# A change to a kernel

A Trainium2 kernel in Tile for eight cores. Each change is traced through the code before it is run; then its result is given, and at the end why.

## The inputs

From the reference program:

~~~python
D_MODEL = 4096
BATCH = 1
SEQ = 256
DEPTH = 1
CHUNK = 64
PLE_DIM = 256
N_Q_HEADS = 32
N_KV_HEADS = 4
GROUP = N_Q_HEADS // N_KV_HEADS
HEAD_DIM = 64
D_ATTN = N_Q_HEADS * HEAD_DIM
D_KV = N_KV_HEADS * HEAD_DIM
WINDOW = 128
WINDOW_CHUNKS = WINDOW // CHUNK
D_CONV = D_MODEL // 2
CONV_WIDTH = 31
N_BRANCHES = 2
RMS_EPS = 1e-6
LN_EPS = 1e-5
D_IN = 3 * D_CONV + 2 * D_ATTN + 2 * D_KV
kernel_name = "hybrid_conformer_conv_swa_sink_block"
_drawn_inputs = setup_float32
def setup_float32(seed: int = 0) -> dict:
    key = jax.random.key(0)
    ks = jax.random.split(key, 19)
    def nrm(k, shape, scale):
        return jax.random.normal(k, shape, jnp.float32) * scale
    return {
        "x": nrm(ks[0], (BATCH, SEQ, D_MODEL), 1.0),
        "p": nrm(ks[1], (DEPTH, BATCH, SEQ, PLE_DIM), 1.0),
        "w_in": nrm(ks[2], (DEPTH, D_MODEL, D_IN), D_MODEL ** -0.5),
        "b_in": nrm(ks[3], (DEPTH, D_IN), 0.02),
        "conv_w": nrm(ks[4], (DEPTH, CONV_WIDTH, D_CONV), CONV_WIDTH ** -0.5),
        "conv_b": nrm(ks[5], (DEPTH, D_CONV), 0.02),
        "conv_ln_g": 1.0 + nrm(ks[6], (DEPTH, D_CONV), 0.02),
        "conv_ln_b": nrm(ks[7], (DEPTH, D_CONV), 0.02),
        "attn_sinks": nrm(ks[8], (DEPTH, N_Q_HEADS), 1.0),
        "w_conv_out": nrm(ks[9], (DEPTH, D_CONV, D_MODEL), D_CONV ** -0.5),
        "w_attn_out": nrm(ks[10], (DEPTH, D_ATTN, D_MODEL), D_ATTN ** -0.5),
        "w_merge": nrm(ks[11], (DEPTH, D_MODEL, N_BRANCHES * D_MODEL), D_MODEL ** -0.5),
        "b_merge": nrm(ks[12], (DEPTH, N_BRANCHES * D_MODEL), 0.02),
        "w_out": nrm(ks[13], (DEPTH, D_MODEL, D_MODEL), D_MODEL ** -0.5),
        "pre_norm_g": 1.0 + nrm(ks[14], (DEPTH, D_MODEL), 0.02),
        "post_norm_g": 1.0 + nrm(ks[15], (DEPTH, D_MODEL), 0.02),
        "w_ple": nrm(ks[16], (DEPTH, PLE_DIM, D_MODEL), PLE_DIM ** -0.5),
        "w_ple_gate": nrm(ks[17], (DEPTH, D_MODEL, D_MODEL), D_MODEL ** -0.5),
        "ple_norm_g": 1.0 + nrm(ks[18], (DEPTH, D_MODEL), 0.02),
    }
def setup_float32(seed=0):
    import zlib
    import numpy as np
    out = dict(_drawn_inputs(seed))
    spreads = {}
    factors = {'conv_ln_g': 15.259,
     'conv_ln_b': 15.903,
     'attn_sinks': 36.86,
     'b_merge': 8.0,
     'pre_norm_g': 2.871,
     'post_norm_g': 14.498,
     'ple_norm_g': 67.256,
     'b_in': 3.68,
     'conv_b': 6.01}
    for name, (base, spread) in spreads.items():
        noise = np.random.default_rng([zlib.crc32(name.encode()), seed]).standard_normal(out[name].shape)
        drawn = base * np.exp(spread * noise) if base else spread * noise
        out[name] = __import__('jax').numpy.asarray(drawn.astype(out[name].dtype))
    for name, factor in factors.items():
        out[name] = (out[name] * factor).astype(out[name].dtype)
    return out
def setup_inputs():
    return {k: jnp.asarray(v).astype(jnp.bfloat16) for k, v in setup_float32(0).items()}
~~~

## The kernel

This version passes the check below.

~~~python
from concourse import mybir
import concourse.bass as bass
from concourse.masks import make_identity
BF = mybir.dt.bfloat16
F32 = mybir.dt.float32
ALU = mybir.AluOpType
ACTF = mybir.ActivationFunctionType
AX = mybir.AxisListType
C8 = ("core_a", "core_b", "hbm")
def input_shard_spec():
    return {
        "conv_w": (None, None, C8),
        "conv_b": (None, C8),
        "conv_ln_g": (None, C8),
        "conv_ln_b": (None, C8),
        "attn_sinks": (None, C8),
        "w_conv_out": (None, None, C8),
        "w_attn_out": (None, None, C8),
        "w_out": (None, None, C8),
        "post_norm_g": (None, C8),
        "w_ple": (None, None, C8),
        "w_ple_gate": (None, None, C8),
        "ple_norm_g": (None, C8),
    }
def kernel(tc, ins, outs):
    with tc.manual_schedule():
        build(tc, ins, outs)
def build(tc, ins, outs):
    nc = tc.nc
    out = outs[0]
    x_in, w_in = ins["x"][0], ins["w_in"][0]
    b_in, w_merge, b_merge = ins["b_in"][0], ins["w_merge"][0], ins["b_merge"][0]
    V, S, P, T = nc.vector, nc.scalar, nc.gpsimd, nc.tensor
    with tc.sbuf_pool(name="cst", bufs=1) as cst, tc.sbuf_pool(name="wp", bufs=8) as wp, \
            tc.sbuf_pool(name="tp", bufs=4) as tp, tc.psum_pool(name="pa", bufs=5) as pa, \
            tc.psum_pool(name="pm", bufs=3) as pm:
        def const(shape, dt, name, tag=""):
            return cst.tile(shape, dt, name=name, tag=tag or name)
        def tmp(shape=(128, 512), dt=F32, name="t", tag="tmp"):
            return tp.tile(list(shape), dt, name=name, tag=tag)
        def acc():
            return pa.tile([128, 512], F32, name="acc", tag="acc")
        def misc(shape=(128, 512), dt=F32):
            return pm.tile(list(shape), dt, name="misc", tag="misc")
        sem_of = {}
        def collective(shared):
            return tc.collective(replica_groups=[list(range(8))], shared_outs=[t[:] for t in shared],
                                 sems=len(shared))
        def bcast_on(cc, dst, src, pat="R p f -> S p R f", sem=None):
            sem = sem_of[id(dst)] if sem is None else sem
            inc = cc.remote_dma_broadcast_einops(dst[:], src[:], remote_sem=sem, repeat=pat)
            cc.wait_inc(sem, inc, acquire=[dst[:]])
        def run(n, body, hooks):
            for i in range(n):
                for f in hooks.get(i, ()):
                    f()
                body(i)
        ld = nc.sync.dma_start
        weight_loads = []
        def ldw(out, in_):
            d = ld(out=out, in_=in_)
            weight_loads.append(d.ins)
            if len(weight_loads) > 4:
                tc.add_manual_dep(d.ins, weight_loads[-5].name,
                                  mybir.DependencyInfo(mybir.DependencyClass.Sync, mybir.DependencyReason.DATA),
                                  reason="bound the queued weight traffic")
        xtag = ["tm00", "tm01", "tm10", "tm11"]
        xt, wA = [None] * 4, [None] * 8
        def load_x(c, eng=nc.sync):
            xt[c] = const([128, 2, 512], BF, f"xt{c}", xtag[c])
            eng.dma_start(out=xt[c][:], in_=x_in[:, 512 * c:512 * c + 512].rearrange("(h p) n -> p h n", p=128))
        def load_wA(c):
            wA[c] = wp.tile([128, 4, 3, 256], BF, name="wA", tag="w")
            for g in range(3):
                ldw(out=wA[c][:, :, g, :],
                   in_=w_in[512 * c:512 * c + 512, bass.ds(pid * 256 + 2048 * g, 256)].rearrange(
                       "(k p) n -> p k n", p=128))
        pg_row = const([18, 128], BF, "pg_row")
        load_x(0, nc.scalar)
        S.dma_start(out=pg_row[0:16, :], in_=ins["pre_norm_g"][0][0:2048].rearrange("(k c) -> k c", c=128))
        pid = nc.partition_id()
        xw = const([128, 2, 256], BF, "xw")
        ld(out=xw[:], in_=x_in[:, bass.ds(pid * 256 + 2048, 256)].rearrange("(h p) n -> p h n", p=128))
        ld(out=pg_row[16:18, :], in_=ins["pre_norm_g"][0][bass.ds(pid * 256 + 2048, 256)].rearrange(
            "(k c) -> k c", c=128))
        load_wA(0)
        sums_y, sums_e = ([const([128, 9, 1], F32, f"sums_{n}{h}") for h in range(2)] for n in "ye")
        for t in (*sums_y, *sums_e):
            V.memset(t[:, 8, :], 4096e-6)
        g_st = const([128, 8, 4], F32, "g_st")
        g_conv = const([128, 8, 2, 256], BF, "g_conv", "r8a")
        g_attn = const([128, 8, 2, 256], BF, "g_attn", "r8b")
        g_m = [const([128, 8, 4, 128], BF, f"g_m{h}", f"gm{h}") for h in range(2)]
        xlo = const([128, 16, 256], BF, "xlo", "x0")
        xhi = const([128, 8, 2, 256], BF, "xhi", "x1")
        g_sx = const([128, 8, 2], F32, "g_sx")
        g_kv = const([128, 8, 128], BF, "g_kv")
        def xg(kt):
            return xlo[:, kt, :] if kt < 16 else xhi[:, (kt - 16) // 2, kt % 2, :]
        g_ys = [sums_y[h][:, 0:8, :] for h in range(2)]
        gx = [const([128, 2, 8, 2, 128], BF, f"g_x1{h}") for h in range(2)]
        g_x1 = [[gx[h][:, q] for q in range(2)] for h in range(2)]
        shared = [xhi, g_sx, g_kv, g_st, g_conv, g_attn, *g_m, *g_ys, *g_x1[0], *g_x1[1]]
        with collective(shared) as cc:
            sem_of.update({id(t): s for t, s in zip(shared, cc.sems)})
            def bcast(dst, src, pat="R p f -> S p R f", cc=cc):
                bcast_on(cc, dst, src, pat)
            ident = const([128, 128], BF, "ident")
            make_identity(nc, ident[:])
            ones = const([128, 128], BF, "ones")
            V.memset(ones[:], 1.0)
            ones1 = const([128, 1], F32, "ones1")
            V.memset(ones1[:], 1.0)
            mhalf = const([128, 4], F32, "mhalf")
            V.memset(mhalf[:], -0.5)
            u = const([128, 2, 288], F32, "u", "s0")
            V.memset(u[:, :, 0:30], 0.0)
            mask = const([128, 128], F32, "mask")
            V.memset(mask[:], 0.0)
            V.memset(mask[0:64, 64:128], -1e30)
            pg_ps = misc([128, 18], BF)
            T.transpose(pg_ps[:], pg_row[:], ident[0:18, 0:18])
            pg = const([128, 18], F32, "pg")
            V.tensor_copy(pg[:], pg_ps[:])
            pxw = misc([128, 2, 256], BF)
            for k in range(2):
                for h in range(2):
                    T.transpose(pxw[:, k, 128 * h:128 * h + 128], xw[:, h, 128 * k:128 * k + 128], ident[:])
            vr = const([80, 128], BF, "vr")
            for g in range(4):
                P.dma_start(out=vr[2 * g:2 * g + 2, :],
                            in_=b_in[bass.ds(pid * 256 + 2048 * g, 256)].rearrange("(j c) -> j c", c=128))
            kvo = (pid >> 1) * 64
            for g in range(2):
                P.dma_start(out=vr[8:9, 64 * g:64 * g + 64], in_=b_in[bass.ds(kvo + 8192 + 256 * g, 64)].unsqueeze(0))
            P.dma_start(out=vr[9:11, :], in_=b_in[bass.ds(pid * 256 + 8704, 256)].rearrange("(j c) -> j c", c=128))
            P.dma_start(out=vr[11:73, :], in_=ins["conv_w"][0].rearrange("t (j c) -> (t j) c", c=128))
            for i, nm in enumerate(("conv_b", "conv_ln_g", "conv_ln_b")):
                P.dma_start(out=vr[73 + 2 * i:75 + 2 * i, :], in_=ins[nm][0].rearrange("(j c) -> j c", c=128))
            sink = const([128, 4], BF, "sink")
            P.dma_start(out=sink[:], in_=ins["attn_sinks"][0].partition_broadcast(128))
            ssq = const([128, 2, 4], F32, "ssq")
            accA = [acc() for _ in range(3)]
            def transposes_x(c):
                px = misc([128, 4, 256], BF)
                for k in range(4):
                    for h in range(2):
                        T.transpose(px[:, k, 128 * h:128 * h + 128], xt[c][:, h, 128 * k:128 * k + 128], ident[:])
                for k in range(4):
                    kt = 4 * c + k
                    V.tensor_scalar(xlo[:, kt, :], px[:, k, :], pg[:, kt:kt + 1], None, ALU.mult)
                for h in range(2):
                    junk = tmp((128, 512), BF, "junk", "junk")
                    S.activation(junk[:], xt[c][:, h, :], ACTF.Square, accum_out=ssq[:, h, c:c + 1])
            vc = const([128, 80], F32, "vc")
            vch = const([128, 80], F32, "vch")
            def vectors():
                vr_ps = misc([128, 80], BF)
                T.transpose(vr_ps[:, 0:79], vr[0:79, :], ident[0:79, 0:79])
                V.tensor_copy(vc[:, 0:79], vr_ps[:, 0:79])
                V.tensor_scalar(vch[:, 0:73], vc[:, 0:73], 0.5, None, ALU.mult)
            def mmA(c, k, g):
                kt = 4 * c + k
                for j in range(2):
                    T.matmul(accA[g][:, 256 * j:256 * j + 256], wA[c][:, k, g, 128 * j:128 * j + 128],
                             xg(kt), start=(kt == 0 and j == 0), stop=(kt == 31),
                             skip_group_check=True)
            xgK = wp.tile([128, 32, 128], BF, name="xgK", tag="w")
            own = (pid & 1) * 128
            def own_tokens(half):
                src = xlo[:] if half == 0 else xhi[:].rearrange("p r k t -> p (r k) t")
                V.tensor_copy(xgK[:, 16 * half:16 * half + 16, :], src[:, :, bass.ds(own, 128)])
            xws = const([128, 2, 256], BF, "xws")
            sxw = const([128, 2], F32, "sxw")
            def send_xw():
                for k in range(2):
                    V.tensor_scalar(xws[:, k, :], pxw[:, k, :], pg[:, 16 + k:17 + k], None, ALU.mult)
                bcast(xhi, xws, "R p k t -> S p R k t")
                for h in range(2):
                    junk = tmp((128, 256), BF, "junk", "junk")
                    S.activation(junk[:], xw[:, h, :], ACTF.Square, accum_out=sxw[:, h:h + 1])
                bcast(g_sx, sxw)
            def rsq(dst, src, scale, eps, n):
                t = tmp((128, n), F32, "rs", "sm")
                V.tensor_scalar(t[:], src, scale, eps, ALU.mult, ALU.add)
                P.tensor_tensor(dst, t[:], mhalf[:, 0:n], ALU.pow)
            def rsq4096(dst, parts):
                t = tmp((128, 1), F32, "rs", "sm")
                V.tensor_reduce(t[:], parts, AX.X, ALU.add)
                P.tensor_tensor(dst, t[:], mhalf[:, 0:1], ALU.pow)
            def rows(cols, n):
                hi = tmp((128, n), BF, "hi", "smb")
                V.tensor_copy(hi[:], cols)
                lo = tmp((128, n), F32, "lo", "sm")
                V.tensor_tensor(lo[:], cols, hi[:], ALU.subtract)
                ps = misc()
                for i in range(n):
                    d = tmp((128, 2, 128), BF, "dg", "dg")
                    V.tensor_scalar(d[:, 0, :], ident[:], cols[:, i:i + 1], None, ALU.mult)
                    V.tensor_scalar(d[:, 1, :], ident[:], lo[:, i:i + 1], None, ALU.mult)
                    T.matmul(ps[:, 128 * i:128 * i + 128], ones[:], d[:, 0, :], start=True, stop=False)
                    T.matmul(ps[:, 128 * i:128 * i + 128], ones[:], d[:, 1, :], start=False, stop=True)
                return ps
            rst = const([128, 2], F32, "rst")
            rbc = const([128, 256], F32, "rbc")
            rbc2 = rbc[:].unsqueeze(1).to_broadcast([128, 2, 256])
            def v2(ap):
                return ap.rearrange("p (j t) -> p j t", j=2)
            hg = const([128, 512], F32, "hg", "s1")
            def rstd():
                ss2 = const([128, 2], F32, "ss2")
                V.tensor_reduce(ss2[:], ssq[:], AX.X, ALU.add)
                ss3 = const([128, 2], F32, "ss3")
                V.tensor_reduce(ss3[:], g_sx[:].rearrange("p r h -> p h r"), AX.X, ALU.add)
                V.tensor_tensor(ss2[:], ss2[:], ss3[:], ALU.add)
                rsq(rst[:], ss2[:], 1.0 / 4096, 1e-6, 2)
            def rstd_rows():
                rps = rows(rst[:], 2)
                S.copy(rbc[:], rps[:, 0:256])
            transposes_x(0)
            load_x(1)
            for c in range(8):
                if c < 7:
                    load_wA(c + 1)
                if c < 2:
                    load_x(c + 2)
                if c < 2:
                    order = [(k, g) for g in range(3) for k in range(4)]
                else:
                    order = [(k, g) for k in range(4) for g in range(3)]
                for i, (k, g) in enumerate(order):
                    if i == 4 and c < 3:
                        transposes_x(c + 1)
                        if c == 0:
                            send_xw()
                    if i == 0 and c == 7:
                        vectors()
                    if i == 8 and c == 7:
                        rstd_rows()
                    mmA(c, k, g)
                if c == 4:
                    own_tokens(0)
                    own_tokens(1)
                    rstd()
            def glu():
                za, zb, zg = tmp(), tmp(), tmp()
                V.tensor_tensor(v2(zb[:]), v2(accA[1][:]), rbc2, ALU.mult)
                V.tensor_tensor(v2(za[:]), v2(accA[0][:]), rbc2, ALU.mult)
                V.tensor_tensor(v2(zg[:]), v2(accA[2][:]), rbc2, ALU.mult)
                tb = tmp()
                for j in range(2):
                    sl = slice(256 * j, 256 * j + 256)
                    S.activation(tb[:, sl], zb[:, sl], ACTF.Tanh, scale=0.5, bias=vch[:, 2 + j:3 + j])
                    V.tensor_scalar(za[:, sl], za[:, sl], vc[:, j:j + 1], None, ALU.add)
                    V.scalar_tensor_tensor(u[:, j, 30:286], tb[:, sl], 1.0, za[:, sl], ALU.add, ALU.mult)
                for j in range(2):
                    sl = slice(256 * j, 256 * j + 256)
                    S.activation(hg[:, sl], zg[:, sl], ACTF.Tanh, scale=0.5, bias=vch[:, 4 + j:5 + j])
                    S.activation(zg[:, sl], zg[:, sl], ACTF.Identity, bias=vc[:, 4 + j:5 + j])
                conv_taps(0, 2)
                V.scalar_tensor_tensor(hg[:], hg[:], 1.0, zg[:], ALU.add, ALU.mult)
                conv_taps(2, 6)
            sel = const([64, 128], BF, "sel")
            V.tensor_copy(sel[:, 0:64], ident[0:64, 0:64])
            V.tensor_copy(sel[:, 64:128], ident[0:64, 0:64])
            qT = const([128, 2, 256], BF, "qT")
            kvT = const([128, 256], BF, "kvT")
            kT = const([128, 256], BF, "kT")
            vb = const([128, 3, 64], BF, "vb")
            pT = [const([128, 2, 2, 128], BF, f"pT{e}") for e in range(2)]
            pbs = [None, None]
            def attn_evac():
                zk = tmp()
                V.tensor_tensor(zk[:, 0:128], accK[:, 0:128], rbc[:, bass.ds(own, 128)], ALU.mult)
                kvh = const([128, 128], BF, "kvh")
                S.activation(kvh[:], zk[:, 0:128], ACTF.Identity, bias=vc[:, 8:9])
                bcast(g_kv, kvh)
                zq = tmp()
                V.tensor_tensor(v2(zq[:]), v2(accQ[:]), rbc2, ALU.mult)
                for j in range(2):
                    S.activation(qT[:, j, :], zq[:, 256 * j:256 * j + 256], ACTF.Identity, bias=vc[:, 6 + j:7 + j])
            def attn_kv():
                V.tensor_copy(kvT[:].rearrange("p (r t) -> p r t", r=2), g_kv[:, bass.ds(pid & 6, 2), :])
                k2p = misc([128, 256])
                T.matmul(k2p[:], sel[:], kvT[0:64, :], start=True, stop=True)
                S.copy(kT[:], k2p[:])
                vp = misc([128, 3, 128], BF)
                for i in range(3):
                    T.transpose(vp[:, i, :], kvT[:, 64 * i:64 * i + 128], ident[:])
                V.tensor_copy(vb[:], vp[:, :, 64:128])
            sc = {}
            def attn_scores():
                sps = []
                for e in range(2):
                    sp = misc([128, 2, 2, 128])
                    pe = slice(64 * e, 64 * e + 64)
                    for pr in range(2):
                        T.matmul(sp[:, 0, pr, :], qT[pe, pr, 0:128], kT[pe, 0:128], start=True, stop=True)
                        for hc in range(2):
                            T.matmul(sp[64 * hc:64 * hc + 64, 1, pr, :], qT[pe, pr, 128 + 64 * hc:192 + 64 * hc],
                                     kT[pe, 64 + 64 * hc:192 + 64 * hc], start=True, stop=True)
                    sps.append(sp)
                mx = const([128, 2, 2, 2], F32, "mx")
                ss = [tmp((128, 2, 128), F32, "ss", "tmp") for _ in range(2)]
                for e in range(2):
                    V.tensor_tensor(ss[e][:], sps[e][:, 0], mask[:].unsqueeze(1).to_broadcast([128, 2, 128]), ALU.add)
                    V.tensor_reduce(mx[:, e, 1, :], sps[e][:, 1], AX.X, ALU.max)
                    V.tensor_reduce(mx[:, e, 0, :], ss[e][:], AX.X, ALU.max)
                sk = const([128, 2, 2, 2], F32, "sk")
                for e in range(2):
                    V.tensor_copy(sk[:, e], sink[:].rearrange("p (r e) -> p e r", e=2)[:, e:e + 1, :].to_broadcast(
                        [128, 2, 2]))
                def flat(t):
                    return t[:].rearrange("p e q r -> p (e q r)")
                m, nm, sd, se, den = (const([128, 2, 2, 2], F32, f"sm_{n}") for n in ("m", "nm", "sd", "se", "den"))
                V.scalar_tensor_tensor(flat(m), flat(mx), 0.125, flat(sk), ALU.mult, ALU.max)
                V.tensor_scalar(flat(nm), flat(m), -1.0, None, ALU.mult)
                V.tensor_tensor(flat(sd), flat(sk), flat(m), ALU.subtract)
                S.activation(flat(se), flat(sd), ACTF.Exp)
                pes = []
                for e in range(2):
                    pe_ = tmp((128, 2, 2, 128), F32, "pe", "tmp")
                    for qt in range(2):
                        for pr in range(2):
                            S.activation(pe_[:, qt, pr, :], ss[e][:, pr, :] if qt == 0 else sps[e][:, 1, pr, :],
                                         ACTF.Exp, scale=0.125, bias=nm[:, e, qt, pr:pr + 1],
                                         accum_out=den[:, e, qt, pr:pr + 1])
                    pes.append(pe_)
                sc.update(den=den, se=se, pes=pes, flat=flat)
            def attn_probs():
                den, se, pes, flat = (sc[n] for n in ("den", "se", "pes", "flat"))
                rd = const([128, 2, 2, 2], F32, "sm_rd")
                V.tensor_tensor(flat(rd), flat(den), flat(se), ALU.add)
                V.reciprocal(flat(rd), flat(rd))
                for e in range(2):
                    pb = const([128, 2, 2, 128], BF, f"pb{e}")
                    V.tensor_tensor(pb[:].rearrange("p q r k -> p (q r) k"), pes[e][:].rearrange("p q r k -> p (q r) k"),
                                    rd[:, e].rearrange("p q r -> p (q r)").unsqueeze(2).to_broadcast([128, 4, 128]),
                                    ALU.mult)
                    pbs[e] = pb
            def attn_pT(e):
                tps = misc([128, 2, 2, 128], BF)
                for qt in range(2):
                    for pr in range(2):
                        T.transpose(tps[:, qt, pr, :], pbs[e][:, qt, pr, :], ident[:])
                S.copy(pT[e][:], tps[:])
            ga = const([128, 512], F32, "ga")
            def attn_gate():
                zz = tmp()
                V.tensor_tensor(v2(zz[:]), v2(accG[:]), rbc2, ALU.mult)
                for j in range(2):
                    sl = slice(256 * j, 256 * j + 256)
                    S.activation(ga[:, sl], zz[:, sl], ACTF.Tanh, scale=0.5, bias=vch[:, 9 + j:10 + j])
                    S.activation(zz[:, sl], zz[:, sl], ACTF.Identity, scale=0.5, bias=vch[:, 9 + j:10 + j])
                conv_taps(14, 16)
                V.scalar_tensor_tensor(ga[:], ga[:], 1.0, zz[:], ALU.add, ALU.mult)
            def attn_pv():
                op = misc([128, 2, 256])
                for e in range(2):
                    pe = slice(64 * e, 64 * e + 64)
                    for pr in range(2):
                        T.matmul(op[pe, pr, 0:128], vb[:, 0, :], pT[e][:, 0, pr, :], start=True, stop=True)
                        for hc in range(2):
                            T.matmul(op[pe, pr, 128 + 64 * hc:192 + 64 * hc], vb[:, 1 + hc, :],
                                     pT[e][:, 1, pr, 64 * hc:64 * hc + 64], start=True, stop=True)
                ato = const([128, 2, 256], BF, "ato")
                V.tensor_tensor(ato[:].rearrange("p j t -> p (j t)"), op[:].rearrange("p j t -> p (j t)"), ga[:],
                                ALU.mult)
                bcast(g_attn, ato, "R p j t -> S p R j t")
            yc = [const([128, 256], F32, f"yc{j}") for j in range(2)]
            def conv_taps(lo, hi):
                for t in range(lo, hi):
                    for j in range(2):
                        if t == 0:
                            V.tensor_scalar(yc[j][:], u[:, j, 0:256], vch[:, 11 + j:12 + j], vc[:, 73 + j:74 + j],
                                            ALU.mult, ALU.add)
                        else:
                            V.scalar_tensor_tensor(yc[j][:], u[:, j, t:t + 256], vch[:, 11 + 2 * t + j:12 + 2 * t + j],
                                                   yc[j][:], ALU.mult, ALU.add)
            ysq = [const([128, 256], F32, f"ysq{j}") for j in range(2)]
            ysum = [const([128, 256], F32, f"ysum{s}") for s in range(2)]
            def conv_squares():
                P.tensor_tensor(ysum[0][:], yc[0][:], yc[1][:], ALU.add)
                for j in range(2):
                    S.activation(ysq[j][:], yc[j][:], ACTF.Square)
                V.tensor_tensor(ysum[1][:], ysq[0][:], ysq[1][:], ALU.add)
            ab = const([128, 4], F32, "ab")
            def conv_stats():
                stp = misc([128, 4])
                for h in range(2):
                    for s in range(2):
                        T.matmul(stp[:, 2 * s + h:2 * s + h + 1], ysum[s][:, 128 * h:128 * h + 128], ones1[:],
                                 start=True, stop=True)
                st = const([128, 4], F32, "st")
                V.tensor_copy(st[:], stp[:])
                bcast(g_st, st)
                st4 = const([128, 4], F32, "st4")
                V.tensor_reduce(st4[:], g_st[:].rearrange("p r f -> p f r"), AX.X, ALU.add)
                mu = const([128, 2], F32, "mu")
                V.tensor_scalar(mu[:], st4[:, 0:2], 1.0 / 2048, None, ALU.mult)
                mu2 = const([128, 2], F32, "mu2")
                V.tensor_tensor(mu2[:], mu[:], mu[:], ALU.mult)
                var = const([128, 2], F32, "var")
                V.scalar_tensor_tensor(var[:], st4[:, 2:4], 1.0 / 2048, mu2[:], ALU.mult, ALU.subtract)
                V.tensor_scalar(var[:], var[:], 0.0, None, ALU.max)
                rsq(ab[:, 0:2], var[:], 1.0, 1e-5, 2)
                V.scalar_tensor_tensor(ab[:, 2:4], mu[:], -1.0, ab[:, 0:2], ALU.mult, ALU.mult)
            def conv_out():
                abps = rows(ab[:], 4)
                cvo = const([128, 2, 256], BF, "cvo")
                t1, yn, th = ([const([128, 256], F32, f"cn{j}{i}") for j in range(2)] for i in range(3))
                for j in range(2):
                    V.tensor_tensor(t1[j][:], yc[j][:], abps[:, 0:256], ALU.mult)
                for j in range(2):
                    V.tensor_tensor(t1[j][:], t1[j][:], abps[:, 256:512], ALU.add)
                    S.activation(yn[j][:], t1[j][:], ACTF.Identity, scale=vc[:, 75 + j:76 + j],
                                 bias=vc[:, 77 + j:78 + j])
                    S.activation(th[j][:], yn[j][:], ACTF.Tanh, scale=0.5)
                for j in range(2):
                    V.scalar_tensor_tensor(th[j][:], th[j][:], 1.0, yn[j][:], ALU.add, ALU.mult)
                    V.scalar_tensor_tensor(cvo[:, j, :], th[j][:], 0.25, hg[:, 256 * j:256 * j + 256],
                                           ALU.mult, ALU.mult)
                bcast(g_conv, cvo, "R p j t -> S p R j t")
            accQ = acc()
            accK = acc()
            wB = [None] * 8
            def load_wB(c):
                wB[c] = wp.tile([128, 4, 384], BF, name="wB", tag="w")
                rs = slice(512 * c, 512 * c + 512)
                ldw(out=wB[c][:, :, 0:256],
                    in_=w_in[rs, bass.ds(pid * 256 + 6144, 256)].rearrange("(k p) n -> p k n", p=128))
                for g in range(2):
                    ld(out=wB[c][:, :, 256 + 64 * g:320 + 64 * g],
                       in_=w_in[rs, bass.ds(kvo + 8192 + 256 * g, 64)].rearrange("(k p) n -> p k n", p=128))
            def b1(kt):
                if kt % 4 == 0:
                    load_wB(kt // 4)
                w, k = wB[kt // 4], kt % 4
                for j in range(2):
                    T.matmul(accQ[:, 256 * j:256 * j + 256], w[:, k, 128 * j:128 * j + 128], xg(kt),
                             start=(kt == 0 and j == 0), stop=(kt == 31), skip_group_check=True)
                T.matmul(accK[:, 0:128], w[:, k, 256:384], xgK[:, kt, :], start=(kt == 0), stop=(kt == 31))
            run(32, b1, {0: [glu]})
            attn_evac()
            conv_taps(6, 13)
            accG = acc()
            wG = [None] * 4
            def b2(kt):
                c, k = kt // 8, kt % 8
                if k == 0:
                    wG[c] = wp.tile([128, 8, 256], BF, name="wG", tag="w")
                    for q in range(2):
                        ldw(out=wG[c][:, 4 * q:4 * q + 4, :],
                            in_=w_in[1024 * c + 512 * q:1024 * c + 512 * q + 512,
                                     bass.ds(pid * 256 + 8704, 256)].rearrange("(k p) n -> p k n", p=128))
                for j in range(2):
                    T.matmul(accG[:, 256 * j:256 * j + 256], wG[c][:, k, 128 * j:128 * j + 128], xg(kt),
                             start=(kt == 0 and j == 0), stop=(kt == 31), skip_group_check=True)
            run(32, b2, {30: [attn_kv]})
            conv_taps(13, 14)
            attn_gate()
            def softmax():
                attn_scores()
                conv_taps(16, 20)
                attn_probs()
                conv_taps(20, 27)
            bm = [const([128, 512], BF, f"bm{g}") for g in range(2)]
            accM = [[acc() for _ in range(2)] for _ in range(2)]
            wM = [None] * 8
            def stage_c(kt):
                c, k = kt // 4, kt % 4
                if k == 0:
                    wM[c] = wp.tile([128, 4, 2, 512], BF, name="wM", tag="w")
                    for q in range(2):
                        for g in range(2):
                            ldw(wM[c][:, 2 * q:2 * q + 2, g, :],
                                w_merge[512 * c + 256 * q:512 * c + 256 * q + 256,
                                        bass.ds(pid * 512 + 4096 * g, 512)].rearrange("(k p) n -> p k n", p=128))
                if kt in (20, 24):
                    g = (kt - 20) // 4
                    ld(out=bm[g][:], in_=b_merge[bass.ds(pid * 512 + 4096 * g, 512)].partition_broadcast(128))
                for h in range(2):
                    for g in range(2):
                        T.matmul(accM[h][g][:], xg(kt)[:, 128 * h:128 * h + 128], wM[c][:, k, g, :],
                                 start=(kt == 0), stop=(kt == 31))
            run(32, stage_c, {2: [softmax], 11: [lambda: attn_pT(0), lambda: attn_pT(1)],
                              14: [attn_pv, lambda: conv_taps(27, 31), conv_squares],
                              20: [conv_stats], 26: [conv_out]})
            tm = [[const([128, 512], F32, f"tm{h}{g}") for g in range(2)] for h in range(2)]
            for h in range(2):
                for g in (1, 0):
                    pre = tmp()
                    V.scalar_tensor_tensor(pre[:], accM[h][g][:], rst[:, h:h + 1], bm[g][:], ALU.mult, ALU.add)
                    S.activation(tm[h][g][:], pre[:], ACTF.Tanh, scale=0.5)
            def load8(src, n, tile):
                tiles = []
                for c in range(n):
                    wt = tile(c)
                    for q in range(4):
                        ldw(wt[:, 2 * q:2 * q + 2, :],
                            src[1024 * c + 256 * q:1024 * c + 256 * q + 256, :].rearrange("(k p) n -> p k n", p=128))
                    tiles.append(wt)
                return tiles
            def ring(c):
                return wp.tile([128, 8, 512], BF, name="wD", tag="w")
            wao = load8(ins["w_attn_out"][0], 2, ring)
            wco = load8(ins["w_conv_out"][0], 2, ring)
            pog = const([128, 512], BF, "pog")
            ld(out=pog[:], in_=ins["post_norm_g"][0].partition_broadcast(128))
            xo = const([128, 2, 512], BF, "xo")
            ld(out=xo[:], in_=x_in[:, bass.ds(pid * 512, 512)].rearrange("(h p) n -> p h n", p=128))
            plg = const([128, 512], BF, "plg")
            ld(out=plg[:], in_=ins["ple_norm_g"][0].partition_broadcast(128))
            pt = const([128, 2, 256], BF, "pt")
            ld(out=pt[:], in_=ins["p"][0, 0].rearrange("(h p) n -> p h n", p=128))
            wpl = const([128, 2, 512], BF, "wpl")
            ld(out=wpl[:], in_=ins["w_ple"][0].rearrange("(k p) n -> p k n", p=128))
            wo = load8(ins["w_out"][0], 4, ring)
            wgx = [const([128, 8, 512], BF, f"wgx{c}", f"x{c}") for c in range(2)]
            wg = load8(ins["w_ple_gate"][0], 4, lambda c: ring(c) if c < 2 else wgx[c - 2])
            mbs = [None, None]
            def m_transposes(h):
                mp = misc([128, 4, 128], BF)
                for j in range(4):
                    T.transpose(mp[:, j, :], mbs[h][:, 128 * j:128 * j + 128], ident[:])
                ms = const([128, 4, 128], BF, f"ms{h}")
                S.activation(ms[:], mp[:], ACTF.Copy, scale=0.5)
                bcast(g_m[h], ms, "R p j t -> S p R j t")
            for h in range(2):
                aA = acc()
                hs = slice(128 * h, 128 * h + 128)
                def d1(kt):
                    T.matmul(aA[:], g_attn[:, kt // 2, kt % 2, hs], wao[kt // 8][:, kt % 8, :],
                             start=(kt == 0), stop=(kt == 15))
                run(16, d1, {8: [lambda: m_transposes(0)]} if h == 1 else {})
                t2 = tmp()
                V.scalar_tensor_tensor(t2[:], tm[h][1][:], 1.0, aA[:], ALU.add, ALU.mult)
                aC = acc()
                for kt in range(16):
                    T.matmul(aC[:], g_conv[:, kt // 2, kt % 2, hs], wco[kt // 8][:, kt % 8, :],
                             start=(kt == 0), stop=(kt == 15))
                t1 = tmp()
                V.scalar_tensor_tensor(t1[:], tm[h][0][:], 1.0, aC[:], ALU.add, ALU.mult)
                mbs[h] = tmp((128, 512), BF, "mb", "junk")
                V.tensor_tensor(mbs[h][:], t1[:], t2[:], ALU.add)
            x1 = [None, None]
            aY = [None, None]
            def stage_e(h, hooks):
                aY[h] = acc()
                def e1(kt):
                    T.matmul(aY[h][:], g_m[h][:, kt // 4, kt % 4, :], wo[kt // 8][:, kt % 8, :],
                             start=(kt == 0), stop=(kt == 31))
                run(32, e1, hooks)
            stage_e(0, {8: [lambda: m_transposes(1)]})
            xbs = [None, None]
            for g in (pog, plg):
                P.tensor_scalar(g[:], g[:], 64.0, None, ALU.mult)
            yrs = [None, None]
            ygs = [None, None]
            def x1_norm(h):
                ys = const([128, 1], F32, f"ys{h}")
                junk = tmp((128, 512), BF, "junk", "junk")
                S.activation(junk[:], aY[h][:], ACTF.Square, accum_out=ys[:])
                bcast_on(cc, g_ys[h], ys)
                yg = tmp()
                V.tensor_tensor(yg[:], aY[h][:], pog[:], ALU.mult)
                yr = const([128, 1], F32, f"yr{h}")
                rsq4096(yr[:], sums_y[h][:].rearrange("p r o -> p (r o)"))
                xb = tmp((128, 512), BF, "xb", "junk")
                for q in range(2):
                    sl = slice(256 * q, 256 * q + 256)
                    V.scalar_tensor_tensor(xb[:, sl], yg[:, sl], yr[:], xo[:, h, sl], ALU.mult, ALU.add)
                xbs[h], yrs[h], ygs[h] = xb, yr, yg
            def x1_send(h):
                for q in range(2):
                    xps = misc([128, 2, 128], BF)
                    for j in range(2):
                        T.transpose(xps[:, j, :], xbs[h][:, 256 * q + 128 * j:256 * q + 128 * j + 128], ident[:])
                    xs = const([128, 2, 128], BF, f"xs{h}{q}")
                    S.copy(xs[:], xps[:])
                    bcast_on(cc, g_x1[h][q], xs, "R p j t -> S p R j t")
                x1[h] = const([128, 512], F32, f"x1f{h}", f"s{h}")
                V.scalar_tensor_tensor(x1[h][:], ygs[h][:], yrs[h][:], xo[:, h, :], ALU.mult, ALU.add)
            pTT = const([128, 2, 256], BF, "pTT")
            def ple_transposes():
                ppt = misc([128, 2, 256], BF)
                for k in range(2):
                    for h in range(2):
                        T.transpose(ppt[:, k, 128 * h:128 * h + 128], pt[:, h, 128 * k:128 * k + 128], ident[:])
                S.copy(pTT[:], ppt[:])
            x1_norm(0)
            stage_e(1, {17: [lambda: x1_send(0)], 24: [ple_transposes]})
            x1_norm(1)
            ple = [None, None]
            def ple_half(h):
                pps = misc()
                for k in range(2):
                    T.matmul(pps[:], pTT[:, k, 128 * h:128 * h + 128], wpl[:, k, :], start=(k == 0), stop=(k == 1))
                ple[h] = const([128, 512], F32, f"pl{h}")
                S.activation(ple[h][:], pps[:], ACTF.Copy, scale=0.5)
            korder = [(r, q, j) for q in range(2) for r in range(8) for j in range(2)]
            aF = [None, None]
            def stage_f(h, hooks):
                aF[h] = acc()
                def f1(i):
                    r, q, j = korder[i]
                    kt = 4 * r + 2 * q + j
                    T.matmul(aF[h][:], g_x1[h][q][:, r, j, :], wg[kt // 8][:, kt % 8, :],
                             start=(i == 0), stop=(i == 31))
                run(32, f1, hooks)
            ple_half(0)
            ple_half(1)
            stage_f(0, {17: [lambda: x1_send(1)]})
        g_es = [sums_e[h][:, 0:8, :] for h in range(2)]
        g_ob = [const([128, 8, 512], BF, f"g_ob{h}", f"gm{h}") for h in range(2)]
        shared = [*g_es, *g_ob]
        with collective(shared) as cc:
            sem_of.update({id(t): s for t, s in zip(shared, cc.sems)})
            def finish(h):
                th = tmp()
                S.activation(th[:], aF[h][:], ACTF.Tanh, scale=0.5)
                e = tmp()
                V.scalar_tensor_tensor(e[:], th[:], 1.0, ple[h][:], ALU.add, ALU.mult)
                es = const([128, 1], F32, f"es{h}")
                junk = tmp((128, 512), BF, "junk", "junk")
                S.activation(junk[:], e[:], ACTF.Square, accum_out=es[:])
                bcast_on(cc, g_es[h], es)
                eg = tmp()
                V.tensor_tensor(eg[:], e[:], plg[:], ALU.mult)
                er = const([128, 1], F32, f"er{h}")
                rsq4096(er[:], sums_e[h][:].rearrange("p r o -> p (r o)"))
                ob = const([128, 512], BF, f"ob{h}")
                V.scalar_tensor_tensor(ob[:], eg[:], er[:], x1[h][:], ALU.mult, ALU.add)
                bcast_on(cc, g_ob[h], ob)
                ld(out=out[0, 128 * h:128 * h + 128, :].rearrange("p (r f) -> p r f", r=8), in_=g_ob[h][:])
            finish(0)
            stage_f(1, {})
            finish(1)
~~~

## The check

Each version is built for the chip and then run in the instruction-level simulator with its race detector on. The run must end, and the outputs must be finite and agree with the reference within bounds. A version can fail by a data race, a semaphore race, a deadlock, NaN or inf, wrong values, a read of memory that it has not written, or a refusal by the build. The simulator fills memory that was never written with NaN and refuses most reads of bytes that still belong to an earlier tile. Tile gives a tile its slot at its first write; tiles of one tag take their slots in the order in which the code first writes them, while other ready work may be reordered; a deadlock over slots is found when the kernel is built.

## Change 1, to the kernel above

~~~diff
--- before.py
+++ after.py
@@ -1,6 +1,7 @@
 from concourse import mybir
 import concourse.bass as bass
 from concourse.masks import make_identity
+from concourse.replica_groups import get_cc_xor_peer_info
 BF = mybir.dt.bfloat16
 F32 = mybir.dt.float32
 ALU = mybir.AluOpType
@@ -600,39 +601,70 @@
                 S.activation(ple[h][:], pps[:], ACTF.Copy, scale=0.5)
             korder = [(r, q, j) for q in range(2) for r in range(8) for j in range(2)]
             aF = [None, None]
-            def stage_f(h, hooks):
-                aF[h] = acc()
+            def stage_f(h, cols, hooks):
+                t = acc()
+                n = cols.stop - cols.start
                 def f1(i):
                     r, q, j = korder[i]
                     kt = 4 * r + 2 * q + j
-                    T.matmul(aF[h][:], g_x1[h][q][:, r, j, :], wg[kt // 8][:, kt % 8, :],
+                    T.matmul(t[:, 0:n], g_x1[h][q][:, r, j, :], wg[kt // 8][:, kt % 8, cols],
                              start=(i == 0), stop=(i == 31))
                 run(32, f1, hooks)
+                return t
             ple_half(0)
             ple_half(1)
-            stage_f(0, {17: [lambda: x1_send(1)]})
+            aF[0] = stage_f(0, slice(0, 512), {17: [lambda: x1_send(1)]})
         g_es = [sums_e[h][:, 0:8, :] for h in range(2)]
-        g_ob = [const([128, 8, 512], BF, f"g_ob{h}", f"gm{h}") for h in range(2)]
-        shared = [*g_es, *g_ob]
+        g_ob = [const([128, 2, 8, 256], BF, f"g_ob{h}", f"gm{h}") for h in range(2)]
+        pieces = [[g_ob[h][:, q] for q in range(2)] for h in range(2)]
+        shared = [*g_es, *pieces[0], *pieces[1]]
         with collective(shared) as cc:
             sem_of.update({id(t): s for t, s in zip(shared, cc.sems)})
-            def finish(h):
-                th = tmp()
-                S.activation(th[:], aF[h][:], ACTF.Tanh, scale=0.5)
-                e = tmp()
-                V.scalar_tensor_tensor(e[:], th[:], 1.0, ple[h][:], ALU.add, ALU.mult)
-                es = const([128, 1], F32, f"es{h}")
+            eg = [const([128, 512], F32, f"eg{h}", f"tm0{h}") for h in range(2)]
+            es = [const([128, 2], F32, f"es{h}") for h in range(2)]
+            def gate_piece(h, t, cols, i):
+                n = cols.stop - cols.start
+                th, e = tmp(), tmp()
+                S.activation(th[:, 0:n], t[:, 0:n], ACTF.Tanh, scale=0.5)
+                V.scalar_tensor_tensor(e[:, 0:n], th[:, 0:n], 1.0, ple[h][:, cols], ALU.add, ALU.mult)
                 junk = tmp((128, 512), BF, "junk", "junk")
-                S.activation(junk[:], e[:], ACTF.Square, accum_out=es[:])
-                bcast_on(cc, g_es[h], es)
-                eg = tmp()
-                V.tensor_tensor(eg[:], e[:], plg[:], ALU.mult)
+                S.activation(junk[:, 0:n], e[:, 0:n], ACTF.Square, accum_out=es[h][:, i:i + 1])
+                return e
+            def send_out(h):
                 er = const([128, 1], F32, f"er{h}")
                 rsq4096(er[:], sums_e[h][:].rearrange("p r o -> p (r o)"))
-                ob = const([128, 512], BF, f"ob{h}")
-                V.scalar_tensor_tensor(ob[:], eg[:], er[:], x1[h][:], ALU.mult, ALU.add)
-                bcast_on(cc, g_ob[h], ob)
-                ld(out=out[0, 128 * h:128 * h + 128, :].rearrange("p (r f) -> p r f", r=8), in_=g_ob[h][:])
-            finish(0)
-            stage_f(1, {})
-            finish(1)
+                ob = [const([128, 256], BF, f"ob{h}{q}", f"cn{h}{q}") for q in range(2)]
+                for q in range(2):
+                    sl = slice(256 * q, 256 * q + 256)
+                    V.scalar_tensor_tensor(ob[q][:], eg[h][:, sl], er[:], x1[h][:, sl], ALU.mult, ALU.add)
+                for arm in tc.SwitchCoreId([mybir.EngineType.Pool], n=256):
+                    rank = arm.logical % 8
+                    to = get_cc_xor_peer_info(arm.logical, rank, node_id_4=arm.node_id_4)
+                    for q in range(2):
+                        cc.remote_dma(pieces[h][q][:, rank, :], ob[q][:], remote_sem=sem_of[id(pieces[h][q])],
+                                      pid=to.peer_pid, routing_id=to.peer_routing_id,
+                                      dma_engine_mask=to.peer_dma_mask)
+                    if rank == 0:
+                        chip = [arm.logical + r for r in range(8)]
+                        inc = sum(get_cc_xor_peer_info(c, r, node_id_4=arm.node_id_4).peer_dma_mask.bit_count()
+                                  for r, c in enumerate(chip))
+                        for q in range(2):
+                            cc.wait_inc(sem_of[id(pieces[h][q])], inc, acquire=[pieces[h][q]])
+                for q in range(2):
+                    ld(out=out[0, 128 * h:128 * h + 128, :].rearrange("p (r f) -> p r f", r=8)[
+                        :, :, 256 * q:256 * q + 256], in_=pieces[h][q])
+            full, left, right = slice(0, 512), slice(0, 384), slice(384, 512)
+            e = gate_piece(0, aF[0], full, 0)
+            bcast_on(cc, g_es[0], es[0][:, 0:1])
+            V.tensor_tensor(eg[0][:], e[:], plg[:], ALU.mult)
+            send_out(0)
+            aL = stage_f(1, left, {})
+            e = gate_piece(1, aL, left, 0)
+            V.tensor_tensor(eg[1][:, left], e[:, 0:384], plg[:, left], ALU.mult)
+            aR = stage_f(1, right, {})
+            e = gate_piece(1, aR, right, 1)
+            est = const([128, 1], F32, "est")
+            V.tensor_tensor(est[:], es[1][:, 0:1], es[1][:, 1:2], ALU.add)
+            bcast_on(cc, g_es[1], est)
+            V.tensor_tensor(eg[1][:, right], e[:, 0:128], plg[:, right], ALU.mult)
+            send_out(1)
~~~

### Trace

1. Hunks in the diff's order.
 - Import of `get_cc_xor_peer_info`.
 - `stage_f` gains `cols` and returns its accumulator; this touches tag `acc` (5 banks) and `wg[...][:, kt % 8, cols]`.
 - `g_ob[h]` becomes `[128, 2, 8, 256]` under tag `gm{h}`; `pieces[h][q]` and the `shared` list grow from 4 to 6 entries, so 6 semaphores.
 - `eg` moves to `const` on tags `tm00`, `tm01`; `es[h]` is `[128, 2]`.
 - `gate_piece` takes over the first half of `finish`.
 - `send_out` takes over the second half: `ob` on tags `cn{h}{q}`, a Pool core switch with `remote_dma`, and `wait_inc` under `if rank == 0:`.
 - Half 1 of stage F is split into columns 0:384 and 384:512, with `est` as the summed square.

2. `stage_f`. For `slice(0, 512)`, n = 512, so the output is 2048 bytes, one bank. For `left`, n = 384 (1536 bytes); for `right`, n = 128 (512 bytes). At i = 0, korder gives (0,0,0), kt = 0, `wg[0][:, 0, cols]`. At i = 16, (0,1,0), kt = 2. At i = 31, (7,1,1), kt = 28+2+1 = 31, `wg[3][:, 7, cols]`. Each group starts once with `start=(i == 0)` and sits alone in its bank, so no clearing of another group's written bits occurs. `aL` and `aR` are separate tiles of five. This closes with `t = acc()`.

3. Do the split pieces index correctly? For `left`, `ple[h][:, cols]` has 384 columns and `th[:, 0:n]` has 384. For `right`, `ple[1][:, 384:512]` meets `th[:, 0:128]`. The consumers read `e[:, 0:384]` into `eg[1][:, left]` and `e[:, 0:128]` into `eg[1][:, right]`. All 512 columns of `eg[1]` are written before `send_out(1)` reads them in two slices. The squares go to `es[1][:, 0:1]` and `es[1][:, 1:2]`; both are added into `est`. For half 0, only column 0 is written and only `es[0][:, 0:1]` is sent. No unwritten column is read.

4. Are the reused tags large enough and free? `tm00` and `tm01` hold 2048 bytes as `xt` (2·512·2) and as `tm[0][0]`, `tm[0][1]` (512·4); `eg` needs 2048. The last reads of `tm[0][*]` are in `t1` and `t2` at h = 0, well before. `cn00`, `cn01`, `cn10`, `cn11` were 1024 bytes for `t1` and `yn`; `ob` is 512 bytes. Their last readers are in `conv_out`. The first-write order within each tag follows the code order. Tag `tmp` has 4 slots; `gate_piece` takes two, and the surviving `e` is read before the next-but-one call needs its slot. No slot cycle appears.

5. The reduction of `e`. `bcast_on(cc, g_es[0], es[0][:, 0:1])` passes an access pattern of one fp32 per partition, stepped 8 bytes between the two columns only, so the shape is [128, 1] like before. `sem_of[id(dst)]` finds the same object held in `g_es`. `sums_e[h]` has the epsilon column `t[:, 8, :]` set at the start, and the broadcast fills 0:8. `rsq4096` then sees nine filled values. This closes with the `wait_inc` inside `bcast_on`, executed on every core.

6. Who receives `ob`? Before, `bcast_on(cc, g_ob[h], ob)` sent every rank's slice to all eight cores. Now each arm computes `rank = arm.logical % 8` and `get_cc_xor_peer_info(arm.logical, rank, ...)`. By its name, the peer is the logical number xor rank: 0^0 = 0, 1^1 = 0, 5^5 = 0, 7^7 = 0. So all eight cores write to rank 0: `pieces[h][q][:, rank, :]`, 128 by 256 elements. The sum `for r, c in enumerate(chip)` counts exactly those eight senders, and the gate `if rank == 0:` agrees that only rank 0 receives. The body of the helper is not printed; its name and the count both support this reading.

7. On rank 0: are the data complete before the store? Two semaphores, one per piece, each receive eight senders' mask bits, and each is waited on once with the sum. The Trainium skill's DMA page states that a participating engine's semaphore write lands only after that engine's data, so only the full count means the data landed; the full sum is what is waited for. Other arms with rank 0 belong to other chips (logical 8, 16, and so on), so they name other machines' waits. Each semaphore carries one transfer per sender, so no later increment can fill an earlier wait. The store maps piece q, rank r to output column 512r + 256q, which is right. Rank 0 closes.

8. On ranks 1 to 7: what fills `pieces[h][q]` before the store? The store is
`ld(out=out[0, ...][:, :, 256 * q:256 * q + 256], in_=pieces[h][q])`, outside both the switch and the rank test, so it runs on all eight cores. On rank 3, for example, the only line naming those bytes as a destination is `cc.remote_dma(pieces[h][q][:, rank, :], ...)`, and no sender addresses rank 3. No local instruction writes `g_ob` either. No arrival wait on those semaphores sits in rank 3's arm.

9. What do those bytes hold there? `g_ob[h]` uses tag `gm{h}` with `bufs=1`, previously `g_m[h]`: 8·4·128·2 = 8192 bytes, equal to 2·8·256·2 = 8192. So rank 3's store would read all 8192 bytes per partition as left by `g_m[h]`, under the name of a tile that was never written on that core. They are finite, so NaN is not the sign. They are bytes of an earlier tile, most reads of which the simulator is stated to refuse. If it did not refuse, ranks 1 to 7 would put merge activations into `out`, and whether these outputs are compared is not printed.

10. Is there a way out for step 9? If the arrival declaration in rank 0's arm is taken as writing the tile on every core, and only rank 0's output is compared, the version passes. Neither is shown. The store has no predicate restricting it to rank 0.

11. Remaining places. The Pool arms issue DMA only, whose SBUF source `ob` is legal, and no GpSimd operand is in PSUM. `V.scalar_tensor_tensor` reads `eg`, `er`, `x1`, all in SBUF. Splitting half 1 leaves the send of `x1` in stage F of half 0 at i = 17, before `g_x1[1]` is used. No cycle of waits appears: ranks 1 to 7 wait for nothing in the output exchange, and rank 0 waits for sends that each core issues.

12. Weighing. The arithmetic, banks, tags and rank 0's counts close. The one open fault is that the store runs on seven cores whose `g_ob` no one writes, over a slot last holding `g_m`. It is met on every schedule at `send_out(0)`. The forecast is a refused read of another tile's data, with the real possibility that only rank 0's result matters and the change is a deliberate gather that passes.

Verdict before the run: it reads memory that it has not written, or goes out of bounds (chance of passing: 40 in 100).

### Result

The version read memory that it had not written, or went out of bounds.

~~~text
concourse.bass_interp.WorkerFailure: Worker process crashed during simulation: 2 (exit code 1), 3 (exit code 1), 4 (exit code 1), 5 (exit code 1), 6 (exit code 1), 7 (exit code 1), 8 (exit code 1)
Worker 2 raised RuntimeError: Attempt to read data for sbuf tensor g_ob0_1557 (id: 203) accessed memory that's potentially conflicting with
- g_m0_140 (line 39, id: 17)
(The other workers' errors are in this exception's `raised`, and on stderr.)
~~~

## Trying a fix

Steps 8 and 9 found this fault. The message's workers 2 to 8 are likely ranks 1 to 7; worker 2's g_ob0 read meets g_m0 in tag gm0. The store must run only where wait_inc announces arrivals, in rank 0's Pool arm, for both halves.

~~~diff
--- before.py
+++ after.py
@@ -651,7 +651,6 @@
                         for q in range(2):
                             cc.wait_inc(sem_of[id(pieces[h][q])], inc, acquire=[pieces[h][q]])
-                for q in range(2):
-                    ld(out=out[0, 128 * h:128 * h + 128, :].rearrange("p (r f) -> p r f", r=8)[
-                        :, :, 256 * q:256 * q + 256], in_=pieces[h][q])
+                            P.dma_start(out=out[0, 128 * h:128 * h + 128, :].rearrange("p (r f) -> p r f", r=8)[
+                                :, :, 256 * q:256 * q + 256], in_=pieces[h][q])
             full, left, right = slice(0, 512), slice(0, 384), slice(384, 512)
             e = gate_piece(0, aF[0], full, 0)
~~~

Ranks 1 to 7 no longer read g_ob, while rank 0's stores wait for their own arm's full counts. Pool issues them because the switch covers only Pool. No send needed by those counts stands behind them, so no wait cycle appears. The main risk is that ranks 1 to 7 now leave out unwritten: a check that compares every core's output would fail. Plain DMAs in some arms are a smaller risk. Chance of passing: 66 in 100.

The patched version passed the check.

The run confirms that stores confined to rank 0's arm clear the refused read, and that the check passes without stores from ranks 1 to 7; the patched version was not run on a chip. The patch cures the fault and keeps the gather. It also adds an order: rank 0's Pool queue now waits for half 0's pieces before its half 1 work. `send_out` serves both halves, so no other place needs mending.

## Why change 1 failed

The rule that decides the case comes from the check's text: most reads of bytes that still belong to an earlier tile are refused, this store's read among them. Before the change, `bcast_on(cc, g_ob[h], ob)` filled `g_ob[h]` on every core, and that protected the unconditional store.

On a chip (not run) those stores would put stale `g_m` values in their `out`; whether that harms depends on whether `out` is per core, which is not printed.

The trace in hindsight. The forecast before the first run was right. Step 8 decided it, with step 9's 8192-byte slot. Step 5 is false: "stepped 8 bytes between the two columns only"; the two fp32 columns are 4 bytes apart, 8 bytes being the row. Its `wait_inc` "executed on every core" is also wrong in the word: the call executes nothing and only declares the count on every core. Step 7 is false: "so they name other machines' waits"; logical 8 is another chip, and a node has 16 chips of 8 cores. Step 11 is false: "ranks 1 to 7 wait for nothing in the output exchange"; their stores after the join wait for the largest count over the arms, which the join pads up locally. Step 6 rested on the unprinted helper, openly. The result settles step 10: the declaration does not write the tile elsewhere, and the unconditional store is refused. The patched version shows no second fault behind the first.

To carry over. When a broadcast to all cores becomes a gather to one, list every later read of the destination and check that it runs only on the receiving core, or that something else fills those bytes on the others; a `wait_inc` in one arm fills the buffer on no core.
